# A change to a kernel

A Trainium2 kernel in raw Bass. Each change is traced through the code before it is run; then its result is given, and at the end why.

## The inputs

From the reference program:

~~~python
D_MODEL = 1024
BATCH = 1
SEQ = 512
DEPTH = 1
DEC_BATCH = 8
DEC_SEQ = 4
PAST_LEN = 4096
PAGE_SIZE = 128
N_BRANCH = 4
BRANCH_W = D_MODEL // N_BRANCH
GDN_H = 4
GDN_DK = 64
GDN_DV = BRANCH_W // GDN_H
HG_H = 4
HG_DK = 64
HG_DV = BRANCH_W // HG_H
SSD_H = 8
SSD_P = BRANCH_W // SSD_H
SSD_N = 64
SSD_G = 2
ML_H = 4
ML_DK = 64
ML_DV = BRANCH_W // ML_H
CONV_K = 4
CHUNK = 64
D_FF = -(-8 * D_MODEL // (3 * 256)) * 256
EPS = 1e-6
NEG = -1e30
GDN_CONV_W = 2 * GDN_H * GDN_DK + GDN_H * GDN_DV
SSD_CONV_W = SSD_H * SSD_P + 2 * SSD_G * SSD_N
IN_SPLITS = (GDN_CONV_W, GDN_H * GDN_DV, GDN_H, GDN_H,
             HG_H * HG_DK, HG_H * HG_DK, HG_H * HG_DV, HG_H * HG_DV,
             SSD_H * SSD_P, SSD_CONV_W, SSD_H,
             ML_H * ML_DK, ML_H * ML_DK, ML_H * ML_DV, ML_H * ML_DV, ML_H, ML_H,
             N_BRANCH * D_MODEL)
kernel_name = 'hybrid_gdn_hgrn2_ssd_mlstm_step'
~~~

The reference program's inputs, by name, type and shape:

~~~text
x_prompt: float32 [1, 512, 1024]
x_sample: float32 [8, 4, 1024]
c_prompt: float32 [1, 1024]
c_sample: float32 [8, 1024]
state_gdn: float32 [1, 8, 4, 64, 64]
state_gdn_conv: float32 [1, 8, 3, 768]
state_hgrn: float32 [1, 8, 4, 64, 64]
state_ssd: float32 [1, 8, 8, 64, 32]
state_ssd_conv: float32 [1, 8, 3, 512]
state_mlstm_c: float32 [1, 8, 4, 64, 64]
state_mlstm_n: float32 [1, 8, 4, 64]
state_mlstm_m: float32 [1, 8, 4]
ada_w: float32 [1, 1024, 6144]
ada_b: float32 [1, 6144]
norm1_w: float32 [1, 1024]
norm2_w: float32 [1, 1024]
w_in: float32 [1, 1024, 7960]
gdn_conv_w: float32 [1, 4, 768]
gdn_conv_b: float32 [1, 768]
gdn_a_log: float32 [1, 4]
gdn_dt_bias: float32 [1, 4]
gdn_norm_w: float32 [1, 64]
hg_lb_logits: float32 [1, 256]
hg_norm_w: float32 [1, 64]
ssd_conv_w: float32 [1, 4, 512]
ssd_conv_b: float32 [1, 512]
ssd_a_log: float32 [1, 8]
ssd_dt_bias: float32 [1, 8]
ssd_d: float32 [1, 8]
ssd_norm_w: float32 [1, 256]
ml_b_i: float32 [1, 4]
ml_b_f: float32 [1, 4]
ml_norm_w: float32 [1, 64]
w_branch: float32 [1, 4, 256, 1024]
w_out: float32 [1, 1024, 1024]
ffn_w_in: float32 [1, 1024, 5632]
ffn_w_out: float32 [1, 2816, 1024]
final_norm_w: float32 [1024]
~~~

## The kernel

This version passes the check below. Parts that the changes do not touch are left out, as marked.

~~~python
from contextlib import ExitStack
import numpy as np
import concourse.bass as bass
from concourse import mybir
F32 = mybir.dt.float32
F32R = mybir.dt.float32r
U32 = mybir.dt.uint32
ALU = mybir.AluOpType
ACT = mybir.ActivationFunctionType
AX = mybir.AxisListType
P = 128
D = 1024
KD = D // P
T = 512
B0, C0, SCR = 5120, 8704, 11264
NB, ND = 8, 4
NS = NB * ND
TA = T + NS
HN = TA // 2
NT = T // P
FF = 2816
KF = FF // P
DK = 64
EPS = 1e-6
BIG = 1e30
R = 4
# ... lines 27 to 34 stand in the diff
BR = [GV, GV + 1, HI, HI + 1, SX, SX + 1, MV, MV + 1]
CONV_G, CONV_S = [0, 1, 2, 3, 4, 5], [18, 19, 20, 21]
R_G, R_S, R_M, NR, R_I, R_B = 4, 32, 64, 96, 96, 100
T_G, T_S, T_M, NCOL = 0, 4, 12, 16
LEVELS = [1, 2, 4, 8, 16, 32]
Y_BANK = [6, 0, 2, 6, 0]
MERGED, MERGED_HI = [0, 1, 2, 3, 6, 7, 8, 9], [14, 15, 16, 17, 28, 29, 4, 5]
GBUF = [10, 11, 24, 25, 20, 21]
Z_TILES = [2 * g + c for g in Z_ORDER for c in range(2)]
LAG = 8
PIECE = KF // 2 * P
M_GATE = len(Z_TILES)
M_WOUT = M_GATE + 4 * KD
M_FFA = M_WOUT + KD
M_FFB = M_FFA + 2 * KF
K_ID, K_B64, K_ONE, K_NEGS, K_RST, K_OWN, K_SGN, K_SUM = 0, 128, 256, 384, 416, 960, 968, 969
K_M64, K_NEG64, K_ID64, K_N = 978, 1362, 1426, 1490
V_ADAB, V_N1, V_N2, V_NF, V_GCW, V_GCB, V_SCW, V_SCB, V_1 = 0, 48, 56, 64, 72, 96, 102, 118, 122
V_SN, V_GN, V_HN, V_MN, V_2 = 122, 124, 125, 126, 127
def host_constants():
    c = np.zeros((P, K_N), np.float32)
    i = np.arange(P)
    c[:, K_ID:K_ID + P] = np.eye(P)
    c[:, K_B64:K_B64 + P] = i[:, None] // DK == i[None] // DK
    c[:, K_ONE:K_ONE + P] = 1
    m, l = i[:, None], i[None]
    for n, s in enumerate(LEVELS):
        c[:, K_M64 + n * DK:K_M64 + (n + 1) * DK] = ((m % DK // (2 * s) == l // (2 * s)) & (m % (2 * s) < s) & (l % (2 * s) >= s))[:, :DK]
    c[:, K_NEG64:K_NEG64 + DK] = np.where(m % DK <= l[:, :DK], 0, -BIG)
    c[:, K_ID64:K_ID64 + DK] = m % DK == l[:, :DK]
    m, l = m[:NS], l[:, :NS]
    c[:NS, K_NEGS:K_NEGS + NS] = np.where((m <= l) & (m // ND == l // ND), 0, -BIG)
    reset = np.ones(TA)
    reset[0:T:DK] = 0
    reset[T::ND] = 0
    c[:, K_RST:K_RST + TA] = reset
    c[:NS, K_OWN:K_OWN + NB] = i[:NS, None] // ND == np.arange(NB)
# ... lines 72 to 152 left out
SEQUENCE += [("mix", _n) for _n in range(EARLY)]
for _n in range(8):
    SEQUENCE += [("ada", _n), ("turn", _n)]
SEQUENCE += [("mix", _n) for _n in range(EARLY, 2 * len(MIX_ORDER))]
# ... lines 157 to 169 left out
def units_through(f):
    return TILE_DONE[2 * MIX_ORDER.index(f // 2) + f % 2]
NEEDS = {
# ... lines 173 to 192 left out
SAMPLE_COSTS = {"g_tokens": 0.9, "g_scale": 1.3, "g_bcast": 0.4, "g_diff": 0.7, "g_decay": 0.34, "g_kk": 0.5, "g_lower": 1.0,
                "g_first": 0.4, "g_t1": 0.3, "g_x": 0.5, "g_xc": 0.3, "g_y": 0.5, "g_upd": 0.8, "g_qk": 0.5, "g_aq": 0.3,
                "g_sk": 0.5, "g_skc": 0.25, "g_u": 2.2, "g_uc": 0.5, "g_ut": 0.4, "g_utc": 3.3, "g_out": 2.2, "g_outc": 0.6,
                "g_state": 2.0, "g_statec": 3.4, "h_qk": 0.4, "h_diag": 0.6, "h_dec": 0.5, "h_sc": 0.42, "h_add": 1.0,
                "h_kd": 0.6, "h_tok": 0.5, "h_tokc": 0.6, "h_out": 2.2, "h_outc": 3.2, "h_state": 2.0, "h_statec": 3.4,
# ... lines 198 to 208 left out
def shared_order(chains):
# ... lines 210 to 215 left out
    split, stage_ = 1, 0
    for e in range(2):
        when[("lo", 0, e)] = 0.0
    left = {c: sum(cost(name, eng, t) + 0.1 for t, name, eng in stages) for c, stages in chains.items()}
    while unit < UNITS or any(at[c] < len(chains[c]) for c in chains):
        best = None
        for c in chains:
            if at[c] >= len(chains[c]):
                continue
            t, name, eng = chains[c][at[c]]
            needs = [when.get(("x", n[1]) if n[0] == "x" else n) for n in NEEDS.get((c, t, name), [])]
            if None in needs:
                continue
            start = max([free[eng], ready[c]] + needs)
            rank = start - WEIGHT * left[c]
            if best is None or rank < best_rank - 1e-9:
                best, best_rank = (start, c, t, name, eng), rank
        if evac:
            start = max(free["act"], evac[0][0])
            if best is None or start <= best[0]:
                best = (start, "x", evac[0][1], "read", "act")
        late, freed = when.get(("s", NT, "s_statec")), when.get(("x", ADA_READ[6]))
        late = max(late, freed + LOADED) if late is not None and freed is not None else None
        if split < (EARLY if late is None else len(mix_tiles)):
            e, side = stage_ // 2, stage_ % 2
            need = ("hi", split, e) if side else ("half", split - 1, e)
            if need in when:
                eng = "dve" if side else "act"
                start = max(free[eng], when[need], late if split >= EARLY else 0.0)
                if best is None or start <= best[0]:
                    best = (start, "x", split, ("lo" if side else "hi") + str(e), eng)
        if unit < UNITS:
            kind, v = SEQUENCE[unit]
            bank = part_ % 2 if kind == "mix" else 0 if kind == "ada" else 1
            needs = [("x", BANK_FREE[(unit, bank)])] if BANK_FREE[(unit, bank)] else []
            if kind == "turn":
# ... lines 252 to 257 stand in the diff
            start = max([free["pe"]] + [when.get(n, 0.0) for n in needs] + ([late + 4.0] if behind and late else []))
            if filler and known:
                for c in chains:
                    if at[c] < len(chains[c]):
                        t, name, eng = chains[c][at[c]]
                        begin = max(free[eng], ready[c]) + (0.0 if eng == "pe" else cost(name, eng, t) + 0.1)
                        if begin < start + FILL:
                            known = False
            if known and (best is None or start < best[0]):
                best = (start, "x", unit, f"part{part_}", "pe")
        start, c, t, name, eng = best
        if c == "x" and name == "read":
            free[eng] = start + 0.5
            when[("x", t + 1)] = free[eng]
            evac.pop(0)
        elif c == "x" and eng != "pe":
            free[eng] = start + 0.7
            when[(name[:2], split, stage_ // 2)] = free[eng] + 0.1
            stage_ += 1
            if stage_ == 4:
                split, stage_ = split + 1, 0
        elif c == "x":
            kind, v = SEQUENCE[t]
            free[eng] = start + {"mix": 1.55, "ada": 0.9, "turn": 0.9}[kind]
            if kind == "mix" and part_ % 2:
                when[("half", v, part_ // 2)] = free[eng] + 0.1
            if (unit, part_) in RESULT:
                evac.append((free[eng] + 0.1, RESULT[(unit, part_)]))
            part_ += 1
            if part_ == PARTS[kind]:
                unit, part_ = unit + 1, 0
        else:
            free[eng] = start + cost(name, eng, t)
            ready[c] = free[eng] + 0.1
            when[(c, t, name)] = ready[c]
            at[c] += 1
            left[c] -= cost(name, eng, t) + 0.1
        out.append((c, t, name, eng))
    while evac:
        out.append(("x", evac.pop(0)[1], "read", "act"))
    return out
def trunk(nc, A, O):
    ctx = ExitStack()
    with ctx:
# ... lines 302 to 306 left out
        ps = ctx.enter_context(nc.psum_tensor("ps", [P, 8, 512], F32))
# ... lines 308 to 332 left out
        twice = [("ring", [P, R, SLOT]),
# ... lines 334 to 336 left out
                 ("high", [P, KD, TA])]
        guards = [nc.sbuf_tensor(name, shape, F32) for name, shape in twice]
        ring, hT, pj, scr, _ = (g.__enter__() for g in guards)
# ... lines 340 to 349 left out
        Q_s, Q_g, Q_h, Q_c = (pj[:, f:f + 2, :].rearrange("k a n -> k (a n)")[:, 0:1024].rearrange("k (p b v) -> k p b v", p=2, b=NB)
                              for f in (SZ, GZ, HG, SB))
# ... lines 352 to 387 left out
        gates = [pj[:, f, :] for f in GBUF] + [Er[:, :], Vr[:, :]]
        def piece(m):
            if m < M_GATE:
                n, e = first["z"] + m // 2, m % 2
                return n, ring[:, n % R, :].rearrange("p (k c) -> p k c", k=KD)[:, :, e * P:(e + 1) * P]
            if m < M_WOUT:
                n, e = first["gate"] + (m - M_GATE) // 2, m % 2
# ... lines 395 to 416 left out
        d_q = {n: sem(f"d_q_{n}") for n in ("gdn", "hgrn", "ssd", "mlstm")}
# ... lines 418 to 420 left out
        w_split_hi, w_split = sem("w_split_hi"), sem("w_split")
        w_done = sem("w_done")
        gate_read = sem("gate_read")
# ... lines 424 to 426 left out
        z_ready = sem("z_ready")
        q_out = {n: sem(f"q_out_{n}") for n in ("ssd", "gdn", "hgrn", "mlstm")}
# ... lines 429 to 448 left out
        gdn = Chain(gdn_s, [s for t in (PRE, *PAIRS) for s in gdn_stages(t)])
        hgrn = Chain(hgrn_s, [s for t in (PRE, *PAIRS) for s in hgrn_stages(t)])
# ... lines 451 to 458 left out
        phases = [("ada1", 8), ("window", len(MIX_ORDER) + 16), ("z", len(Z_ORDER)), ("gate", 16), ("wout", 4), ("ffa", 22), ("ffb", 16)]
# ... lines 460 to 463 left out
        counts = dict(phases)
        window, last_unit, load_of = [("ada1", n) for n in range(8)], {}, {}
        for u, (kind, v) in enumerate(SEQUENCE):
            if kind == "mix" and v % 2 == 0:
                load_of[("mixer", v // 2)] = len(window)
                window.append(("mixer", v // 2))
            if kind == "mix":
                last_unit[("mixer", v // 2)] = RESULT[(u, 3)]
            if kind == "ada":
                for e in range(2):
                    load_of[("ada2", 2 * v + e)] = len(window)
                    window.append(("ada2", 2 * v + e))
# ... lines 476 to 484 left out
        def _(sp):
# ... lines 486 to 492 left out
            def load(kind, slot, idx):
                full = ring[:, slot, :]
                if kind in ("ada1", "ada2", "mixer", "z", "wout"):
                    src = kp({"ada1": "ada_w", "ada2": "ada_w", "mixer": "w_in", "z": "w_in", "wout": "w_out"}[kind])
                    if kind in ("mixer", "z"):
                        c0 = GROUP_COLS[(MIX_ORDER if kind == "mixer" else Z_ORDER)[idx]]
# ... lines 499 to 507 left out
                        sp.dma_start(dst[:, :, e, :], kp("w_in")[:, :, c0:c0 + P]).then_inc(w_in_slot[slot], 16)
                elif kind == "ffa":
                    dst = full.rearrange("p (k e c) -> p k e c", k=KD, e=2)
                    for e in range(2):
                        sp.dma_start(dst[:, :, e, :], kp("ffn_w_in")[:, :, bass.ds(idx * P + e * FF, P)]).then_inc(w_in_slot[slot], 16)
                else:
                    dst = full[:, 0:11 * P].rearrange("p (k c) -> p k c", c=P)
                    e, d = idx
                    for k0, k1 in ((0, 6), (6, 11)):
                        sp.dma_start(dst[:, k0:k1, :], kp("ffn_w_out")[:, 11 * e + k0:11 * e + k1, bass.ds(d * P, P)]).then_inc(w_in_slot[slot], 16)
            def vectors():
                rows = lambda a, n: A[a].rearrange("o (r c) -> (o r) c", c=P)
                for name, at, n in (("ada_b", V_ADAB, 48), ("norm1_w", V_N1, 8), ("norm2_w", V_N2, 8),
                                    ("gdn_conv_b", V_GCB, 6), ("ssd_conv_b", V_SCB, 4)):
                    sp.dma_start(vrow[at:at + n, 0, :], rows(name, n)).then_inc(d_vec, 16)
                sp.dma_start(vrow[V_NF:V_NF + 8, 0, :], A["final_norm_w"].rearrange("(r c) -> r c", c=P)).then_inc(d_vec, 16)
                sp.dma_start(vrow[V_GCW:V_GCW + 24, 0, :], A["gdn_conv_w"].rearrange("o k (r c) -> (o k r) c", c=P)).then_inc(d_vec, 16)
                sp.dma_start(vrow[V_SCW:V_SCW + 16, 0, :], A["ssd_conv_w"].rearrange("o k (r c) -> (o k r) c", c=P)).then_inc(d_vec, 16)
                sp.dma_start(vrow[0:2, 1, :], rows("ssd_norm_w", 2)).then_inc(d_vec, 16)
                for n, name in enumerate(("gdn_norm_w", "hg_norm_w", "ml_norm_w")):
                    for h in range(2):
                        sp.dma_start(vrow[2 + n:3 + n, 1, h * DK:(h + 1) * DK], A[name]).then_inc(d_vec, 16)
                sp.dma_start(hrow[0:1, 256:264], A["ssd_d"]).then_inc(d_vec, 16)
                sp.dma_start(hrow[0:1, 0:256], A["hg_lb_logits"]).then_inc(d_vec, 16)
            def slot_of(kind, idx):
                return (first[kind] + idx) % R
            for idx in range(counts["ada1"]):
                if idx == R:
                    vectors()
                if idx >= R:
                    sp.wait_ge(w_used, idx - R + 1)
                load("ada1", slot_of("ada1", idx), idx)
            sp.wait_ge(zeroed, 1)
            for at, c0, w in ((R_G, C_GA, 4), (R_S, C_DT, 8), (R_M, C_MF, 4), (R_B, C_GB, 4), (R_I, C_MI, 4)):
                sp.dma_start(wsm[:, :, at:at + w], kp("w_in")[:, :, c0:c0 + w]).then_inc(d_wsm, 16)
            for at, name, c in ((R_G, "gdn_dt_bias", 0), (R_S, "ssd_dt_bias", 0), (R_M, "ml_b_f", 0),
                                (R_G, "gdn_a_log", 1), (R_S, "ssd_a_log", 1), (R_M, "ml_b_i", 2)):
# ... lines 545 to 551 stand in the diff
                if held == "ada1":
                    sp.wait_ge(w_used, hidx + 1)
                else:
                    sp.wait_ge(x_done, last_unit[(held, hidx)] + 1)
                load(kind, n % R, idx)
                if n == 11:
                    pre.after(sp, 0, "xc7")
                    sp.dma_start(x_out, part(0, KD * TA)).then_inc(d_xout, 16)
                    sp.dma_start(s_hist[0:3 * NB, :], A["state_ssd_conv"][0].rearrange("b k c -> (b k) c")).then_inc(d_hist, 16)
                    pre.after(sp, 0, "norm1")
                    sp.wait_ge(d_xout, 16)
                    sp.dma_start(g_hist[0:3 * NB, :], A["state_gdn_conv"][0].rearrange("b k c -> (b k) c")).then_inc(d_hist, 16)
                if n == 14:
                    for p in range(2):
                        for q in range(2):
                            at, h = slice(q * DK, (q + 1) * DK), 2 * p + q
                            for Qx, name, d in ((Q_g, "state_gdn", "gdn"), (Q_h, "state_hgrn", "hgrn")):
                                sp.dma_start(Qx[at, p], A[name][0, :, h].rearrange("b k v -> k b v")).then_inc(d_q[d], 16)
                            sp.dma_start(Q_n[at, p, :], A["state_mlstm_n"][0, :, h].rearrange("b k -> k b")).then_inc(d_q["mlstm"], 16)
                    for g in range(2):
                        for j in range(4):
                            sp.dma_start(Qs(Q_s)[g * DK:(g + 1) * DK, j], A["state_ssd"][0, :, 4 * g + j].rearrange("b n v -> n b v")).then_inc(d_q["ssd"], 16)
            rest.after(sp, NT, "s_statec")
            for p in range(2):
                for q in range(2):
                    sp.dma_start(Q_c[q * DK:(q + 1) * DK, p], A["state_mlstm_c"][0, :, 2 * p + q].rearrange("b k v -> k b v")).then_inc(d_q["mlstm"], 16)
            stored_at = [0]
            def store(dst, src):
                sp.dma_start(dst, src).then_inc(stored, 16)
                stored_at[0] += 16
            def heads(dst, S):
                for p in range(2):
                    for q in range(2):
                        store(dst[2 * p + q], S[q * DK:(q + 1) * DK, p])
            def qheads(dst, S, name):
                for p in range(2):
                    for q in range(2):
                        sp.dma_start(dst[:, 2 * p + q].rearrange("b k v -> k b v"), S[q * DK:(q + 1) * DK, p]).then_inc(q_out[name], 16)
            def lift_weights(d):
                if d >= 2:
                    sp.wait_ge(lin_done, 4 * (d - 1))
                sp.dma_start(wb_slot[d % 2], A["w_branch"][0].rearrange("n (k p) c -> p (n k) c", p=P)[:, :, d * P:(d + 1) * P]).then_inc(d_wb[d % 2], 16)
            for g in range(2):
                for j in range(4):
                    sp.dma_start(O[13][0, :, 4 * g + j].rearrange("b n v -> n b v"), Qs(Q_s)[g * DK:(g + 1) * DK, j]).then_inc(q_out["ssd"], 16)
                    store(O[5][0, 0, 4 * g + j], S_s[g * DK:(g + 1) * DK, j])
            gdn.after(sp, NT, "g_statec")
            qheads(O[10][0], Q_g, "gdn")
# ... lines 600 to 609 stand in the diff
                    lift_weights(0)
                    rest.after(sp, NT, "m_normc")
                    lift_weights(1)
                    qheads(O[15][0], Q_c, "mlstm")
                if idx in (2, 3, 4):
                    out, S = ((4, S_h), (2, S_g), (7, S_c))[idx - 2]
                    if idx == 3:
                        gdn.after(sp, PAIRS[-1], "g_outc11")
                    heads(O[out][0, 0], S)
                if idx in (5, 6):
                    p = idx - 5
                    for q in range(2):
                        store(O[16][0, :, 2 * p + q].rearrange("b k -> k b"), Q_n[q * DK:(q + 1) * DK, p, :])
                        store(O[8][0, 0, 2 * p + q].unsqueeze(1), S_n[q * DK:(q + 1) * DK, p, 0:1])
                if idx == 7:
                    store(O[9][0].rearrange("o h -> h o"), MTr[R_M:R_M + 4, T - 1:T])
                    store(O[17][0].rearrange("b h -> h b"), MTr[R_M:R_M + 4, T + ND - 1:TA:ND])
                    sp.dma_start(part(0, KD * TA), x_out).then_inc(d_xin, 16)
                if idx >= 8 and idx % 2 == 0:
                    lift_weights(idx // 2 - 2)
            for idx in range(R):
                sp.wait_ge(w_split, M_GATE + 2 * (counts["gate"] - R + idx) + 2)
                load("wout", slot_of("wout", idx), idx)
                if idx % 2 == 0:
                    lift_weights(6 + idx // 2)
            for idx in range(R):
                sp.wait_ge(w_split, M_WOUT + 2 * idx + 2)
                load("ffa", slot_of("ffa", idx), idx)
            with sp.Fori(0, 4) as i:
                for r in range(R):
                    sp.wait_ge(w_split, i * (2 * R) + (M_FFA + 2 * r + 2))
                    load("ffa", slot_of("ffa", r), i * R + (R + r))
            for idx in range(5 * R, counts["ffa"]):
                sp.wait_ge(w_split, M_FFA + 2 * (idx - R) + 2)
                load("ffa", slot_of("ffa", idx), idx)
            for idx in range(R):
                sp.wait_ge(w_split, M_FFB - 2 * (R - idx) + 2)
                load("ffb", slot_of("ffb", idx), (idx % 2, idx // 2))
            with sp.Fori(0, 3) as i:
                for r in range(R):
                    sp.wait_ge(w_split, i * R + (M_FFB + r + 1))
# ... lines 651 to 657 left out
            for name, n in (("ssd", 8), ("gdn", 4), ("hgrn", 4), ("mlstm", 4)):
                sp.wait_ge(q_out[name], 16 * n)
# ... lines 660 to 679 left out
        def _(pe):
# ... lines 681 to 697 left out
            for d in range(KD):
# ... lines 699 to 705 left out
                for h in range(2):
                    last = mm(ps[:, 4 + h, 0:HN], ones, hT[:, d, h * HN:(h + 1) * HN], d == 0, d == KD - 1)
# ... lines 708 to 715 left out
            def sum_squares(d, n):
                pe.wait_ge(squared, n + d + 1)
                for h in range(2):
                    last = mm(ps[:, 4 + h, 0:HN], ones, pair_buf[d % 2][:, h * HN:(h + 1) * HN], d == 0, d == KD - 1)
# ... lines 720 to 724 left out
            def unit_part(u, part_):
# ... lines 726 to 729 left out
                if kind == "mix":
# ... lines 731 to 734 left out
                    for k in range(4 * e, 4 * e + 4):
                        if v == 0 and h == 0:
                            pe.wait_ge(h_split, k + 2)
                        c = slice(h * HN, (h + 1) * HN)
                        last = three(ps[:, bank, 0:HN], wh[:, k % 4, :], wl[:, k % 4, :], h_hi[:, k, c], h_lo[:, k, c], k == 0, k == KD - 1)
# ... lines 740 to 858 left out
            def gdn_pe():
# ... lines 860 to 864 left out
                for n in range(4):
                    gdn.begin(pe, PRE, f"g_l2_{n}")
                    for h in range(2):
                        last = mm(ps[:, 4 + h, 0:HN], b64, part(544 * n, TA)[:, h * HN:(h + 1) * HN])
# ... lines 869 to 1126 left out
            def rest_pe():
                rest.begin(pe, PRE, "s_w")
                pe.wait_ge(h_split, KD + 1)
                for h in range(2):
                    c = slice(h * HN, (h + 1) * HN)
                    for k in range(KD):
                        last = three(ps[:, 2 + h, 0:HN], wsm_hi[:, k, :], wsm_lo[:, k, :], h_hi[:, k, c], h_lo[:, k, c], k == 0, k == KD - 1)
# ... lines 1134 to 1148 left out
                for t in range(NT + 1):
# ... lines 1150 to 1161 left out
                    for r in blocks_of(t):
                        for g in range(2):
                            mm(ps[r, 2 + g, 0:l], pj[half(g), SB, tok(r)], pj[half(g), SC, tok(r)])
                    tr(ps[0:w, 2, 128:256], pj[:, SB, c])
# ... lines 1166 to 1202 left out
                    pe.wait_ge(d_q["ssd"], 128)
# ... lines 1204 to 1222 left out
                for t in range(NT + 1):
# ... lines 1224 to 1257 left out
                    else:
                        rest.begin(pe, t, "m_out")
                        pe.wait_ge(d_q["mlstm"], 128)
# ... lines 1261 to 1286 left out
            def product(m, bank, hi, lo, start=True, stop=True, at=None, tiles_split=None, tiles=act_split):
                pe.wait_ge(w_split, (m if at is None else at) + 1)
                wh, wl = parts(m)
                n = len(hi)
                for k in range(n):
                    if tiles_split is not None:
                        pe.wait_ge(tiles, tiles_split + k + 1)
                    for h in range(2):
                        c = slice(h * HN, (h + 1) * HN)
                        o = ps[:, bank + h, 0:HN]
# ... lines 1297 to 1299 left out
                last.then_inc(w_done, 1)
            h_parts = [h_hi[:, k, :] for k in range(KD)], [h_lo[:, k, :] for k in range(KD)]
            for k in range(M_WOUT + LAG):
                if k < M_WOUT:
                    if k >= 2:
                        pe.wait_ge(gate_read, k - 1)
                    product(k, 2 * (k % 2), *h_parts)
                if 2 <= k < 6:
                    n = k - 2
                    mid.begin(pe, 0, f"o_ss{n}")
                    for f in range(2):
                        for h in range(2):
                            last = mm(ps[:, 4 + 2 * f + h, 0:HN], ones if n == 2 else b64, rms[n][f][:, h * HN:(h + 1) * HN])
                    last.then_inc(mid_s, 1)
                if k >= M_GATE + LAG:
                    j = k - M_GATE - LAG
# ... lines 1316 to 1322 left out
                    for h in range(2):
                        for kk in range(2):
                            last = mm(ps[:, 4 + 2 * (j % 2) + h, 0:HN], wb_slot[d % 2][:, 2 * n + kk, :],
                                      pj[:, BR[2 * n + kk], h * HN:(h + 1) * HN], kk == 0, kk == 1)
# ... lines 1327 to 1347 left out
            pe.wait_ge(w_split, M_FFA + 2)
            for k in range(KD):
                pe.wait_ge(act_split, KD + 2 + k)
                for e in range(2):
                    wh, wl = parts(M_FFA + e)
                    for h in range(2):
                        c = slice(h * HN, (h + 1) * HN)
                        last = three(ps[:, 4 * e + h, 0:HN], wh[:, k, :], wl[:, k, :], h_hi[:, k, c], h_lo[:, k, c], k == 0, k == KD - 1)
                    if k == KD - 1:
                        last.then_inc(w_done, 1)
# ... lines 1358 to 1400 left out
        def _(act):
            pre.begin(act, 0, "silc")
            act.wait_ge(d_c, 32)
            act.activation(ctok(pj)[0:NB + 1, :], ctok(pj)[0:NB + 1, :], ACT.Silu).then_inc(pre_s, 1)
            def ada_out(b):
                act.activation(ada_rows[:, b * 512:(b + 1) * 512], ps[:, (2, 3, 6, 7)[b], :], ACT.Copy)
            for d in range(KD):
# ... lines 1408 to 1410 left out
                pre.begin(act, 0, f"xc{d}")
                act.activation(xT0[:, d, 0:T], ps[:, 0, :], ACT.Copy)
                act.activation(xT0[:, d, T:TA], ps[:, 1, 0:NS], ACT.Copy)
                act.drain().then_inc(pre_s, 1)
            act.wait_ge(w_used, KD)
            ada_out(3)
            def rsqrt(chain, name, dst, src, scale):
                chain.begin(act, 0, name)
                act.wait_ge(zeroed, 2)
                act.activation(dst, src, ACT.Ln, scale=scale, bias=colp[:, 3:4])
                act.drain()
                act.activation(dst, dst, ACT.Exp, scale=-0.5)
                act.drain().then_inc(chain.sem, 1)
            two = lambda b: b.rearrange("p (h n) -> p h n", h=2)
            rsqrt(pre, "rs1", two(rstd[:, :]), ps[:, 4:6, 0:HN], 1.0 / D)
            def weights_high(i, e):
                raw, _ = mix_weights(i, e)
                n = load_of[("mixer", i // 2)]
                landed(act, n % R, n)
                if i and e == 0:
                    act.wait_ge(x_half, i)
                elif i:
                    act.wait_ge(x_done, TILE_DONE[i - 1])
                act.activation(mix_hi(e), raw, ACT.Copy).then_inc(x_split_hi, 1)
            for e in range(2):
                weights_high(0, e)
            pre.begin(act, 0, "norm1")
            act.wait_ge(normed, 1)
            act.activation(h_hi[:, :, T:TA], hT[:, :, T:TA], ACT.Copy).then_inc(h_split_hi, 1)
            for k in range(KD):
                act.wait_ge(normed, k + 2)
                act.activation(h_hi[:, k, 0:T], hT[:, k, 0:T], ACT.Identity, bias=mod[:, k, 0:1]).then_inc(h_split_hi, 1)
            act.drain().then_inc(pre_s, 1)
            def read_group(g):
                act.wait_ge(x_done, g + 1)
                u, part_ = READ_OF[g]
# ... lines 1447 to 1454 stand in the diff
                else:
                    c0 = 16 + 4 * v
                    act.activation(mod[:, c0:c0 + 4, :].rearrange("p c b -> p (c b)"), ps[:, 1, 0:36], ACT.Copy).then_inc(x_read, 1)
            def gdn_act():
                for n, f in enumerate(CONV_G):
                    gdn.begin(act, PRE, f"g_silu{n}")
                    act.activation(pj[:, f, :], g_acc[:, 544 * (n % 2):544 * (n % 2 + 1)], ACT.Silu).then_inc(gdn_s, 1)
                    yield
                for n in range(4):
                    gdn.begin(act, PRE, f"g_l2r{n}")
                    x = part(2176 + 544 * n, TA)
                    act.activation(two(x), ps[:, 4:6, 0:HN], ACT.Ln, bias=colp[:, 3:4])
                    act.drain()
                    act.activation(x, x, ACT.Exp, scale=-0.5).then_inc(gdn_s, 1)
                    yield
                for t in PAIRS:
                    w, n4 = (P, 512) if t < NT else (NS, 4 * NS)
                    gdn.begin(act, t, "g_decay")
                    act.activation(gD[0:w, 0:n4], gD[0:w, 0:n4], ACT.Exp).then_inc(gdn_s, 1)
                    yield
                    gdn.begin(act, t, "g_t1")
                    act.activation(gT[0:w, 0:n4], ps[0:w, 4, 0:n4], ACT.Copy).then_inc(gdn_s, 1)
                    yield
                    for n in levels_of(t)[1:]:
                        gdn.begin(act, t, f"g_xc{n}")
                        act.activation(gX[0:w, 0:n4], ps[0:w, 4, 0:n4], ACT.Copy).then_inc(gdn_s, 1)
                        yield
                    gdn.begin(act, t, "g_skc")
                    if t < NT:
                        act.activation(g_w[:, 0:256], ps[:, 4, P:P + 256], ACT.Copy)
                        act.activation(g_sk.rearrange("k (j b x) -> k b j x", j=2, b=2),
                                       ps[:, 4:6, :].rearrange("k b (a x) -> k b a x", x=P)[:, :, 0:4:3, :], ACT.Copy)
                        act.drain().then_inc(gdn_s, 1)
                    else:
                        act.activation(g_sk[:, 0:2 * w], ps[:, 4, 0:2 * w], ACT.Copy).then_inc(gdn_s, 1)
                    yield
            def hgrn_act():
# ... lines 1492 to 1502 left out
                for m in range(2):
                    act.activation(pj[:, HQ + m, :], pj[:, HQ + m, :], ACT.Silu)
# ... lines 1505 to 1527 left out
            def rest_act():
                rest.begin(act, PRE, "s_whi")
                act.wait_ge(d_wsm, 80)
                act.activation(wsm_hi, wsm, ACT.Copy).then_inc(rest_s, 1)
# ... lines 1532 to 1535 left out
                act.activation(two(Vr[0:32, :]), ps[R_I:P, 2:4, 0:HN], ACT.Sigmoid)
# ... lines 1537 to 1540 left out
                act.drain()
                act.activation(ln, e, ACT.Ln, bias=1.0)
                act.drain().then_inc(rest_s, 1)
                yield
                rest.begin(act, PRE, "s_rexp")
                act.activation(Er[0:NR, :], Er[0:NR, :], ACT.Exp)
                act.activation(RK(scr), RK(scr), ACT.Exp)
                act.activation(Vr[R_M:NR, :], MTr[R_M:NR, :], ACT.Exp, scale=-1.0)
                act.drain().then_inc(rest_s, 1)
                yield
                for n, f in enumerate(CONV_S):
                    rest.begin(act, PRE, f"s_silu{n}")
                    act.activation(pj[:, f, :], s_acc[:, 544 * (n % 2):544 * (n % 2 + 1)], ACT.Silu).then_inc(rest_s, 1)
                    yield
                for name, n in (("s_decay", 8), ("m_decay", 4)):
                    for t in range(NT + 1):
                        w, l = (P, DK) if t < NT else (NS, NS)
                        rest.begin(act, t, name)
                        act.activation(bD[0:w, 0:n * l], bD[0:w, 0:n * l], ACT.Exp).then_inc(rest_s, 1)
                        yield
            gens = {"g": gdn_act(), "h": hgrn_act(), "s": rest_act()}
            for chain, t, name, engine in order:
                if engine == "act" and chain == "x" and name == "read":
                    read_group(t)
                elif engine == "act" and chain == "x":
                    weights_high(t, int(name[-1]))
                elif engine == "act":
                    next(gens[chain])
            def high(m, at=None, n_at=None):
                n, src = piece(m)
                landed(act, n % R, n if n_at is None else n_at)
                if m >= 2:
                    act.wait_ge(w_done, (m if at is None else at) + (-1))
                hi, _ = parts(m)
                act.activation(hi, src, ACT.Copy).then_inc(w_split_hi, 1)
            rest.after(act, NT, "m_normc")
# ... lines 1577 to 1586 stand in the diff
                    act.wait_ge(lin_read, k - len(gates) + 1)
                act.activation(two(gates[k % len(gates)]), ps[:, 2 * (k % 2):2 * (k % 2) + 2, 0:HN], ACT.Sigmoid).then_inc(gate_read, 1)
# ... lines 1589 to 1606 stand in the diff
                        act.activation(two(rms[n][f]), ps[:, 4 + 2 * f:6 + 2 * f, 0:HN], ACT.Ln,
                                       scale=1.0 / (P if n == 2 else DK), bias=colp[:, 3:4])
                    act.drain().then_inc(mid_s, 1)
                    for f in range(2):
# ... lines 1611 to 1626 stand in the diff
            for d in range((4 * KD - 4 - LAG) // 4, 6):
                merged_high(d)
            act.wait_ge(lin_done, 4 * KD - 3)
            merged_high(6)
            merged_high(7)
            for j in range(KD):
                high(M_WOUT + j + 2)
            rsqrt(mid, "rs2", two(rstd[:, :]), ps[:, 4:6, 0:HN], 1.0 / D)
            act.wait_ge(normed, KD + 2)
            act.activation(h_hi[:, :, T:TA], hT[:, :, T:TA], ACT.Copy).then_inc(high_done, 1)
            for k in range(KD):
                act.wait_ge(normed, KD + k + 3)
                act.activation(h_hi[:, k, 0:T], hT[:, k, 0:T], ACT.Identity, bias=mod[:, 24 + k, 0:1]).then_inc(high_done, 1)
            def ff_act(i, r, last=False):
                e = r % 2
                m = M_FFA + 2 * ((r + 1) % R) if not last else M_FFB
                for q in range(2):
                    at = i * 2 + (M_FFA + 2 + q)
                    high(m + q, at=at, n_at=i + (first["ffa"] + 1) if not last else None)
                    if q == 0:
                        act.wait_ge(w_done, i * 2 + (M_FFA + 1))
                        act.wait_ge(lin_read, i + (4 * KD - 1))
                        act.activation(two(pair_buf[e][:, :]), ps[:, 2 * e:2 * e + 2, 0:HN], ACT.Silu).then_inc(tile_read, 1)
            with act.Fori(0, KF // R) as i:
                for r in range(R):
                    ff_act(i * R + r, r)
            ff_act(KF - 2, 0)
            for k in range(8):
                act.activation(f_hi[k], pj[:, 8 + k, :], ACT.Copy).then_inc(act_hi, 1)
            ff_act(KF - 1, 1, last=True)
            mid.after(act, 0, "ffac")
            for k in range(8, KF):
                act.activation(f_hi[k], pj[:, 8 + k, :], ACT.Copy).then_inc(act_hi, 1)
            with act.Fori(0, 3) as i:
                for r in range(R):
                    high(M_FFB + (2 + r) % R, at=i * R + (M_FFB + 2 + r), n_at=i * R + (first["ffb"] + 2 + r))
            for q in range(2):
                high(M_FFB + 14 + q)
            rsqrt(mid, "rs3", two(rstd[:, :]), ps[:, 4:6, 0:HN], 1.0 / D)
# ... lines 1666 to 1671 left out
        def _(dve):
# ... lines 1673 to 1764 left out
            two = lambda b: b.rearrange("p (h n) -> p h n", h=2)
# ... lines 1766 to 1788 left out
            def rest_pre():
# ... lines 1790 to 1796 left out
                ts(two(z), ps[0:NR, 2:4, 0:HN], colp[0:NR, 0:1], cst[0:NR, K_SGN:K_SGN + 1], ADD, MUL)
# ... lines 1798 to 1817 left out
                cp(two(iv[R_M:NR, :]), ps[R_I:P, 2:4, 0:HN])
# ... lines 1819 to 1947 left out
            def gdn_samples_dve():
# ... lines 1949 to 2005 left out
                gdn.begin(dve, t, "g_statec")
# ... lines 2007 to 2089 left out
            def hgrn_dve():
                yield from hgrn_pre()
                for t in PAIRS:
# ... lines 2093 to 2169 left out
                    hgrn.begin(dve, t, "h_statec")
# ... lines 2171 to 2308 left out
                        yield
            gens = {"g": gdn_dve(), "h": hgrn_dve(), "s": rest_dve()}
            for chain, t, name, engine in order:
                if engine == "dve" and chain == "x":
                    weights_low(t, int(name[-1]))
                elif engine == "dve":
                    next(gens[chain])
            mid.begin(dve, 0, "mod2")
            gdn.after(dve, PAIRS[-1], "g_outc11")
            hgrn.after(dve, PAIRS[-1], "h_outc1")
            rest.after(dve, NT, "m_normc")
            dve.wait_ge(x_read, GROUPS)
            tt(mod[:, 16:48, :], mod[:, 16:48, :], ada_bias(16, 48), ADD)
            done(mid)
            def low(m, at=None):
                _, src = piece(m)
                hi, lo = parts(m)
                dve.wait_ge(w_split_hi, (m if at is None else at) + 1)
                dve.tensor_tensor(lo, src, hi.bitcast(F32), SUB).then_inc(w_split, 1)
            for m in range(3):
                low(m)
            for n in range(4):
                gate_t = (GZ, HG, SZ, MO)[n]
                mid.begin(dve, 0, f"o_sq{n}")
                if n == 2:
                    dve.wait_ge(z_ready, 2)
                for f in range(2):
                    o = pj[:, BR[2 * n + f], :]
                    if n == 2:
                        tt(o, o, pj[:, gate_t + f, :], MUL)
                    dve.tensor_tensor(rms[n][f], o, o, MUL)
                done(mid)
                low(n + 3)
            for n in range(4):
                gate_t = (GZ, HG, SZ, MO)[n]
                dve.wait_ge(rms_ready, n + 1)
                for f in range(2):
# ... lines 2346 to 2362 stand in the diff
            for k in range(4 * KD):
                if M_GATE + k + LAG + 1 < M_WOUT + 2:
                    low(M_GATE + k + LAG + 1)
                dve.wait_ge(lin_done, k + 1)
                dve.wait_ge(gate_read, M_GATE + k + 1)
                lift = ps[:, 4 + 2 * (k % 2):6 + 2 * (k % 2), 0:HN]
                gate_t = two(gates[k % len(gates)])
                out = merged_t(pj, k // 4)
                if k % 4 == 0:
                    dve.tensor_tensor(two(out), gate_t, lift, MUL).then_inc(lin_read, 1)
                    dve.drain()
                else:
                    dve.tensor_tensor(two(Rr[:, :]), gate_t, lift, MUL).then_inc(lin_read, 1)
                    dve.drain()
                    dve.tensor_tensor(out, out, Rr[:, :], ADD)
                    dve.drain()
                    if k % 4 == 3:
                        dve.drain().then_inc(merged, 1)
                if k % 4 == 0 and k >= 8:
                    merged_low(k // 4 - 2)
            mid.begin(dve, 0, "upc")
            done(mid)
            merged_low(6)
            merged_low(7)
            dve.wait_ge(d_xin, 16)
            def residual(pieces, d, c0):
                par = d % 2
                dve.wait_ge(w_done, pieces)
                gt = mod[:, c0 + d, :]
                n1 = T - HN
                dve.scalar_tensor_tensor(out=xT[:, d, 0:HN], in0=ps[:, 2 * par, 0:HN], scalar=gt[:, 0:1], in1=xT[:, d, 0:HN], op0=MUL, op1=ADD)
                dve.scalar_tensor_tensor(out=xT[:, d, HN:T], in0=ps[:, 2 * par + 1, 0:n1], scalar=gt[:, 0:1], in1=xT[:, d, HN:T], op0=MUL, op1=ADD)
                m = Rr[:, 0:NS].rearrange("p (b t) -> p b t", t=ND)
                tt(m, ps[:, 2 * par + 1, n1:HN].rearrange("p (b t) -> p b t", t=ND), gt[:, 1:9].unsqueeze(2).to_broadcast([P, NB, ND]), MUL)
                dve.tensor_tensor(xT[:, d, T:TA], xT[:, d, T:TA], Rr[:, 0:NS], ADD)
                dve.drain().then_inc(tile_read, 1)
# ... lines 2399 to 2402 left out
            for d in range(KD):
                low(M_WOUT + d + 2)
# ... lines 2405 to 2419 left out
            def ff_dve(i, r, last=False):
                e = r % 2
                m = M_FFA + 2 * ((r + 1) % R) if not last else M_FFB
                low(m, at=i * 2 + (M_FFA + 2))
                low(m + 1, at=i * 2 + (M_FFA + 3))
                dve.wait_ge(tile_read, i + (tiles_before["ffa"] + 1))
                dve.wait_ge(w_done, i * 2 + (M_FFA + 2))
                out = pj[:, 8 + i, :] if isinstance(i, int) else pj[:, bass.ds(i + 8, 1), :].rearrange("p o n -> p (o n)")
                dve.tensor_tensor(two(out), two(pair_buf[e][:, :]), ps[:, 4 + 2 * e:6 + 2 * e, 0:HN], MUL).then_inc(lin_read, 1)
# ... lines 2429 to 2442 left out
            for d in range(KD):
                if d < KD - 1:
                    low(M_FFB + 2 * d + 2)
                    low(M_FFB + 2 * d + 3)
# ... lines 2447 to 2501 left out
~~~

## The check

Each version is built for the chip and then run in the instruction-level simulator with its race detector on. The run must end, and the outputs must be finite and agree with the reference within bounds. A version can fail by a data race, a semaphore race, a deadlock, NaN or inf, wrong values, a read of memory that it has not written, or a refusal by the build. The simulator fills memory that was never written with NaN and refuses most reads of bytes that still belong to an earlier tile.

## Change 1, to the kernel above

~~~diff
--- before.py
+++ after.py
@@ -27,8 +27,8 @@
 SLOT = 2048
 MIX_ORDER = [0, 1, 2, 9, 10, 4, 5, 6, 11, 12, 13]
 EARLY = 2 * len(MIX_ORDER)
-MIX_ORDER += [8, 14]
-Z_ORDER = [3, 7]
+MIX_ORDER += [8, 14, 3, 7]
+Z_ORDER = []
 GROUP_COLS = [0, 256, 512, 768, 1032, 1288, 1544, 1800, 2056, 2312, 2568, 2832, 3088, 3344, 3600]
 C_GB, C_GA, C_DT, C_MI, C_MF, C_GATE = 1024, 1028, 2824, 3856, 3860, 3864
 GQ, GK, GV, GZ, HQ, HF, HI, HG, SZ, SX, SB, SC, MQ, MK, MV, MO = 0, 2, 4, 6, 8, 10, 12, 14, 16, 18, 20, 21, 22, 24, 26, 28
@@ -252,6 +252,8 @@
                 needs.append(("x", ADA_READ[v]))
             if kind == "mix":
                 needs.append(("lo", v, part_ // 2))
+                if v >= EARLY and MIX_ORDER[v // 2] in (3, 7):
+                    needs.append(("g", NT, "g_statec") if MIX_ORDER[v // 2] == 3 else ("h", NT, "h_statec"))
             behind = kind == "mix" and v >= EARLY
             filler = unit >= EARLY
             known = all(n in when for n in needs) and not (behind and late is None)
@@ -545,7 +547,7 @@
                 w = A[name].shape[1]
                 sp.dma_start(colp[at:at + w, c:c + 1], A[name].rearrange("o h -> h o")).then_inc(d_row, 16)
             sp.dma_start(hrow[64:68, 0:NB * 5:5], A["state_mlstm_m"][0].rearrange("b h -> h b")).then_inc(d_st, 16)
-            loads = window + [("z", n) for n in range(counts["z"])]
+            loads = window
             for n in range(8, len(loads)):
                 kind, idx = loads[n]
                 held, hidx = loads[n - R]
@@ -600,10 +602,10 @@
             hgrn.after(sp, NT, "h_statec")
             qheads(O[12][0], Q_h, "hgrn")
             for idx in range(counts["gate"]):
-                if idx < 2:
+                if idx < R:
                     sp.wait_ge(x_done, TILE_DONE[EARLY + 2 * idx + 1])
                 else:
-                    sp.wait_ge(w_split, 2 * idx - 2)
+                    sp.wait_ge(w_split, 2 * (idx - R) + 2)
                 load("gate", slot_of("gate", idx), idx)
                 if idx == 1:
                     hgrn.after(sp, PAIRS[-1], "h_outc1")
@@ -1447,8 +1449,8 @@
                 kind, v = SEQUENCE[u]
                 if kind == "mix":
                     f, h = 2 * MIX_ORDER[v // 2] + v % 2, part_ % 2
-                    if f == SZ:
-                        act.wait_ge(q_out["ssd"], 128)
+                    if f in (SZ, GZ, HG):
+                        act.wait_ge(*{SZ: (q_out["ssd"], 128), GZ: (q_out["gdn"], 64), HG: (q_out["hgrn"], 64)}[f])
                     act.activation(pj[:, f, h * HN:(h + 1) * HN], ps[:, h, 0:HN], ACT.Copy).then_inc(x_read, 1)
                 elif kind == "ada":
                     act.activation(rstd[:, 0:512], ps[:, 0, :], ACT.Copy).then_inc(x_read, 1)
@@ -1577,10 +1579,6 @@
             high(0)
             hgrn.after(act, PAIRS[-1], "h_outc1")
             high(1)
-            def z_out(m):
-                act.wait_ge(w_done, m + 1)
-                act.wait_ge(q_out[("gdn", "hgrn")[m // 2]], 64)
-                act.activation(two(pj[:, Z_TILES[m], :]), ps[:, 2 * (m % 2):2 * (m % 2) + 2, 0:HN], ACT.Copy).then_inc(gate_read, 1)
             def gate_out(k):
                 act.wait_ge(w_done, M_GATE + k + 1)
                 if k >= len(gates):
@@ -1589,18 +1587,17 @@
             def merged_high(d):
                 act.wait_ge(merged, d + 1)
                 act.activation(m_hi[d], merged_t(pj, d), ACT.Copy).then_inc(act_hi, 1)
-            for z in (SZ, SZ + 1):
+            act.drain()
+            for z in (SZ, SZ + 1, GZ, GZ + 1, HG, HG + 1):
                 act.activation(pj[:, z, :], pj[:, z, :], ACT.Silu).then_inc(z_ready, 1)
-            act.drain()
             for z in (MO, MO + 1):
                 act.activation(pj[:, z, :], pj[:, z, :], ACT.Sigmoid).then_inc(z_ready, 1)
-            for m in range(M_GATE + 2):
+            for m in range(6):
                 n = m - 2
                 high(m + 2)
-                if m < M_GATE:
-                    z_out(m)
-                else:
-                    gate_out(m - M_GATE)
+                if m == GBUF.index(SB):
+                    act.wait_ge(q_out["mlstm"], 64)
+                gate_out(m)
                 if n >= 0:
                     mid.begin(act, 0, f"o_rs{n}")
                     for f in range(2):
@@ -1611,16 +1608,10 @@
                         act.activation(rms[n][f], rms[n][f], ACT.Exp, scale=-0.5)
                     act.drain().then_inc(rms_ready, 1)
             act.drain()
-            high(M_GATE + 4)
-            gate_out(2)
-            for z in (GZ, GZ + 1, HG, HG + 1):
-                act.activation(pj[:, z, :], pj[:, z, :], ACT.Silu).then_inc(z_ready, 1)
-            for k in range(3, 4 * KD):
-                if k == GBUF.index(SB):
-                    act.wait_ge(q_out["mlstm"], 64)
+            for k in range(6, 4 * KD):
+                high(k + 2)
                 if k == len(GBUF):
                     act.wait_ge(branch_ready, 1)
-                high(M_GATE + k + 2)
                 gate_out(k)
                 if k >= LAG + 4 and (k - LAG) % 4 == 0 and k < 4 * KD - 3:
                     merged_high((k - LAG) // 4 - 1)
@@ -2346,17 +2337,16 @@
                     o = pj[:, BR[2 * n + f], :]
                     wn = (V_GN, V_HN, V_SN + f, V_MN)[n]
                     stt(o, o, vt[:, wn:wn + 1], rms[n][f], MUL, MUL)
-                low(n + 7)
+                if n + 7 <= LAG:
+                    low(n + 7)
             for n in range(4):
                 gate_t = (GZ, HG, SZ, MO)[n]
                 if n != 2:
-                    dve.wait_ge(z_ready, (6, 8, 2, 4)[n])
+                    dve.wait_ge(z_ready, (4, 6, 2, 8)[n])
                     for f in range(2):
                         o = pj[:, BR[2 * n + f], :]
                         tt(o, o, pj[:, gate_t + f, :], MUL)
                 dve.drain().then_inc(branch_ready, 1)
-            low(11)
-            low(12)
             def merged_low(d):
                 dve.wait_ge(act_hi, d + 1)
                 dve.tensor_tensor(m_lo[d], merged_t(pj, d), m_hi[d].bitcast(F32), SUB).then_inc(act_split, 1)
~~~

### Trace

1. Hunks in order.
 - MIX_ORDER gains groups 3 and 7 (15 groups) and Z_ORDER empties.
 - `shared_order` adds needs for those groups.
 - SP `loads` loses the z list.
 - The gate loads' waits change.
 - `read_group` gains q_out waits for GZ and HG.
 - `z_out` goes.
 - The ACT silus are regrouped, with the drain moved and z_ready renumbered.
 - The ACT gate loops are re-cut and the `SB` wait moves.
 - DVE `low` calls are trimmed and the z_ready values changed.

2. Constants. Z_TILES is empty, so M_GATE=0, M_WOUT=32, M_FFA=40, M_FFB=84 (old values 4, 36, 44, 88). The window phase was 13+16=29 plus z 2, and is now 15+16=31 plus z 0. With ada1 8 in front, the gate loads still begin at 39, slot 3. Every M_ constant drops by 4, so parity is unchanged. `GROUP_COLS[3]`=768 and `[7]`=1800 are the columns the z loads used.

3. Ring reuse. Is a slot overwritten too early? The last four window loads are mixers 8, 14, 3, 7 at 35..38. Gate idx 0..3 take 39..42, the same slots, and wait `TILE_DONE[EARLY + 2 * idx + 1]`, which is tiles 23, 25, 27, 29: the second tile of each group. Gate idx 4 waits w_split 2, so low(0) and low(1) have read idx 0. Idx 15 waits 24, which is low(23), the second tile of idx 11. Wout idx 0 waits 2*12+2=26, pieces 24 and 25 of idx 12. The counts agree.

4. GZ and HG as targets. `Q_g` lies in pj[6:8] and `Q_h` in pj[14:16]. The read of f=6 waits q_out gdn 64 and that of f=14 waits hgrn 64: four DMAs of 16 each, `qheads` having 2x2. The f+1 tiles are read later in the same ACT stream. SP issues these DMAs after `g_statec` and `h_statec`, which follow the sample outputs in the costs' stage order. No overwrite of live state shows.

5. Can that wait deadlock? SP must first finish window loads 37 and 38 (held by ada2 units), `s_statec`, then `g_statec`. `shared_order` puts PE's GZ unit after `("g", NT, "g_statec")`, a key of the form `(c, t, name)`, and late tiles already follow `s_statec` through `late`. Everything producing the state therefore stands before the blocked ACT read. HG needs `h_statec` likewise. SP's earlier commands need no gate progress. No cycle.

6. Silus. Reads by ACT now end with HG+1, and `act.drain()` stands before the first Silu, so the copies have finished. z_ready: SZ 1,2; GZ 3,4; HG 5,6; MO 7,8. DVE waits 2 for `o_sq2`, then `(4, 6, 2, 8)` for GZ, HG, (SZ skipped), MO. The numbers match, and the removed drain's job for MO is done by the earlier one.

7. First gate loop. m=0: high(2) waits w_done 1, from product 0; gate_out(0) waits w_done 1 and brings gate_read to 1. PE k=2 waits gate_read 1. m=2: high(4), gate_out(2), then `o_rs0`, after PE's `o_ss0` at k=2. m=5: high(7), gate_out(5), `o_rs3` from PE k=5. DVE supplies low(0..2), then low(3..6) after `o_sq0..3`. Product 5 needs low(5), made after `o_sq2`, and high(5) came at m=3. This advances.

8. Second loop. ACT k=6: high(8) before `branch_ready` 1. DVE needs rms_ready 1..4, low(7), low(8), then the branch loop. High(8) is already issued, so the wait is met. DVE k=0 does low(9), needing high(9) from ACT k=7. PE k=8 does product 8 and lift j=0. Gate_out(8) waits lin_read 1, given by DVE k=0 after lin_done 1 and gate_read 1. Middle: ACT k=12 wants merged 1 from DVE k=3, which needs lin_done 4 at PE k=11 and low(12), whose high came at ACT k=10. End: high reaches 33 at k=31, low(k+9) stops at 33, and `M_WOUT + j + 2` starts at 34. No gap or repeat.

9. lift_weights. SP idx 8 waits lin_done 4 (PE k=11, gate load 5). Idx 14 waits 16 (PE k=23, load 11). Wout idx 2 waits 24 (PE k=31, load 15). Each needed load is already issued.

10. Gate buffers written earlier: pj 10, 11, 24, 25, 20, 21, then Er and Vr. HF and MK are dead after `h_outc1` and `m_normc`, on which ACT waited. SB and SC hold Q_c: m=4 is `GBUF.index(SB)` and waits q_out mlstm 64, stored by SP at gate idx 1 without needing gate progress. Er and Vr keep the `branch_ready` wait.

11. Could a gate buffer be an `rms` tile? The `rms` addresses are left out. The old gate_out(0..2) ran on w_done 5..7, before DVE's `stt` of n=0 (low(7) follows it), so pj 10, 11 and 24 already had no ordering against the `stt` reads. For 25, 20 and 21 the printed lines give no sign of overlap.

12. The restore `sp.dma_start(part(0, KD * TA), x_out)` at idx 7 formerly followed w_split 12, hence low(11), after the branch loop. Now it follows w_split 8, after `stt` n=0 only. Would it overwrite `rms` read by `stt` n=1..3? That depends on whether `rms` lies in `part(0, 4352)`, which is left out. The surviving `branch_ready` wait before Er and Vr suggests `rms` uses those tiles; nothing printed puts it in scr. This stays the open risk.

13. PSUM. Products 0 and 1 use banks 0..3. DVE waits `x_read` GROUPS and `m_normc` before low(0), so old readers are done. Banks 4..7 keep their o_ss-then-lift order. The Trainium skill asks that semaphores guard PSUM by bank, and these waits do.

14. Weighing. The counters, lags and silu numbers all fit a shift by four. The riskiest new access printed is ACT's write to GZ and HG, closed by `GZ: (q_out["gdn"], 64), HG: (q_out["hgrn"], 64)`. The earlier restore into scr is possible trouble but unsupported by printed addresses; if it strikes, it would be a data race. The forecast is a pass.

Verdict before the run: it passes the check (chance of passing: 66 in 100).

### Result

The version passed the check. It also gave the right result on a Trainium2 chip.

## Why change 1 passed

A near version deadlocked:

~~~text
DeadlockException: Deadlock detected!
simulate(): machine quiescent with 7 timeline(s) still parked — deadlock:
  Core 0: DVE waits for ACT, ACT waits for DVE.
  The program has branches, so an instruction said to be still to come may never run.
  Core 0: DVE is stuck at I-11234 (TensorTensor, kernel.py:2318): w_split_hi (Sem118) is 9 and must be >= 10. ACT I-9449 (Activation, kernel.py:1577) would add 1, but comes 4 instructions after I-9445, where ACT is stuck; 50 more instructions would add to it.
[cut]
~~~

From that version to this one:

~~~diff
--- before.py
+++ after.py
@@ -2338,5 +2338,5 @@
                     wn = (V_GN, V_HN, V_SN + f, V_MN)[n]
                     stt(o, o, vt[:, wn:wn + 1], rms[n][f], MUL, MUL)
-                if n + 7 <= LAG + 1:
+                if n + 7 <= LAG:
                     low(n + 7)
             for n in range(4):
~~~

The tightest place is the handshake over `branch_ready`. At k=6, ACT runs `high(k + 2)`, which is `high(8)`, and then `act.wait_ge(branch_ready, 1)`. `high(9)` comes only at k=7. DVE gives `branch_ready` after its `stt` loop, so every `low` in that loop must have an m of 8 or less.

`if n + 7 <= LAG:` with LAG=8 allows only `low(7)` and `low(8)`. `low(8)` waits for w_split_hi 9, which `high(0)` to `high(8)` supply before ACT blocks. `low(9)` is left to trip k=0 of the later DVE loop, after `branch_ready`.

The near version's `<= LAG + 1` also issued `low(9)` at n=2. That needs w_split_hi 10, and the message says "is 9 and must be >= 10", with ACT's next increment 4 instructions past where ACT is stuck. The part of the message shown does not name the semaphore ACT is stuck on, but it has ACT waiting for DVE. The code makes it `branch_ready`: of the waits printed between `high(8)` and `high(9)`, it is the one that DVE answers.

The rule, from the code: before the `branch_ready` increment, DVE may wait only for `high` pieces that ACT issues before its `branch_ready` wait. In the kernel before the change, `high(M_GATE + k + 2)` followed the `branch_ready` wait, but at k=6 it was `high(12)`. `high(11)` had been issued at k=5, so the loop's last call, `low(10)`, was already covered.

The trace in hindsight. The forecast was right. Step 8 decided it: `high(8)` stands before the `branch_ready` wait, and `low(9)` waits until after that signal.

Step 11 is false where it says the old gate_out(0..2) "ran on w_done 5..7, before DVE's `stt` of n=0". Those counts need only `low(4)` to `low(6)`, and no printed line orders the sigmoids of the old gate_out(1) and gate_out(2) before that `stt`. Its conclusion of no ordering is also too wide: the old gate_out(0) came before rms_ready 3, which the `stt` of n=2 waits for, and the old gate_out(1) before rms_ready 4, which that of n=3 waits for.

Steps 11 and 12 rested on the left-out `rms` addresses, and step 5 partly on left-out chain lines. The clean simulator run reported no race from the earlier gate writes or the restore at idx 7, whose wait fell from w_split 12 to 8. The chip run gave the right result, which does not prove those accesses ordered.

To carry over. When a pipelined lookahead is re-cut around a semaphore handshake, list the highest piece the producer issues before it blocks, and check that the consumer asks for nothing higher before it gives the releasing signal.
